# Prefetch of the output projection's operands during the last head's matmuls, with reassigned staging slots

A Trainium2 kernel in Tile, reviewed for correctness before it was run.

## The reference

~~~python
import jax, jax.numpy as jnp
from jax import lax
import numpy as np
D_MODEL = 1024
BATCH = 1
SEQ = 1024
DEPTH = 1
N_MIXERS = 2
N_HGRN_LAYERS = (DEPTH + N_MIXERS - 1) // N_MIXERS
N_ATTN_LAYERS = (DEPTH - 1 + N_MIXERS - 1) // N_MIXERS
HGRN_HEAD_DIM = 128
HGRN_HEADS = D_MODEL // HGRN_HEAD_DIM
HGRN_CHUNK = 64
ATTN_HEADS = 16
ATTN_HEAD_DIM = D_MODEL // ATTN_HEADS
DILATED_GROUPS = ((128, 1), (512, 4), (2048, 16))
N_GROUPS = len(DILATED_GROUPS)
ATTN_BLOCK = 128
MLP_HIDDEN = 4 * D_MODEL
NORM_EPS = 1e-6
kernel_name = "hybrid_hgrn2_dilated_attn_trunk"
def _rmsnorm(x, gain):
    xf = x.astype(jnp.float32)
    y = xf * lax.rsqrt(jnp.mean(xf * xf, axis=-1, keepdims=True) + NORM_EPS)
    return (y * gain.astype(jnp.float32)).astype(x.dtype)
def _hgrn2_chunk_scan(q, k, v, log_f):
    b, s, h, dk = q.shape
    dv = v.shape[-1]
    nc = s // HGRN_CHUNK
    def to_chunks(t):
        return t.reshape(b, nc, HGRN_CHUNK, h, t.shape[-1]).transpose(1, 0, 3, 2, 4)
    causal = jnp.tril(jnp.ones((HGRN_CHUNK, HGRN_CHUNK), dtype=bool))
    def step(state, inp):
        qi, ki, vi, gi = inp
        cum = jnp.cumsum(gi, axis=2)
        o_inter = jnp.einsum('bhtk,bhkv->bhtv', qi * jnp.exp(cum), state)
        diff = cum[:, :, :, None, :] - cum[:, :, None, :, :]
        decay = jnp.exp(jnp.where(causal[:, :, None], diff, -jnp.inf))
        scores = jnp.einsum('bhtk,bhtsk,bhsk->bhts', qi, decay, ki)
        o_intra = jnp.einsum('bhts,bhsv->bhtv', scores, vi)
        last = cum[:, :, -1:, :]
        k_dec = ki * jnp.exp(last - cum)
        new_state = (jnp.exp(last[:, :, 0, :])[..., None] * state
                     + jnp.einsum('bhsk,bhsv->bhkv', k_dec, vi))
        return new_state, o_inter + o_intra
    init = jnp.zeros((b, h, dk, dv), jnp.float32)
    _, o = lax.scan(step, init, (to_chunks(q), to_chunks(k), to_chunks(v), to_chunks(log_f)))
    return o.transpose(1, 0, 3, 2, 4).reshape(b, s, h, dv)
def _hgrn2_mixer(h, w_in, lower_bound, out_norm, w_out):
    b, s, _ = h.shape
    proj = h @ w_in
    q, f, i, g = jnp.split(proj, 4, axis=-1)
    ff = f.astype(jnp.float32)
    lb = lower_bound.astype(jnp.float32)
    log_f = jnp.logaddexp(jnp.log(lb), jnp.log1p(-lb) + jax.nn.log_sigmoid(ff))
    k = (1.0 - lb) * jax.nn.sigmoid(-ff)
    qf = jax.nn.silu(q.astype(jnp.float32)) * (HGRN_HEAD_DIM ** -0.5)
    heads = lambda t: t.reshape(b, s, HGRN_HEADS, HGRN_HEAD_DIM)
    o = _hgrn2_chunk_scan(heads(qf), heads(k), heads(i.astype(jnp.float32)), heads(log_f))
    o = o * lax.rsqrt(jnp.mean(o * o, axis=-1, keepdims=True) + NORM_EPS)
    o = o.reshape(b, s, D_MODEL) * out_norm.astype(jnp.float32) * jax.nn.silu(g.astype(jnp.float32))
    return o.astype(h.dtype) @ w_out
def _banded_causal_attention(q, k, v, reach):
    n, l, h, dh = q.shape
    blk = ATTN_BLOCK
    nb = -(-l // blk)
    lp = nb * blk
    qb = jnp.pad(q, ((0, 0), (0, lp - l), (0, 0), (0, 0))).reshape(n, nb, blk, h, dh)
    pad_kv = ((0, 0), (blk, lp - l), (0, 0), (0, 0))
    kp = jnp.pad(k, pad_kv).reshape(n, nb + 1, blk, h, dh)
    vp = jnp.pad(v, pad_kv).reshape(n, nb + 1, blk, h, dh)
    kb = jnp.concatenate([kp[:, :-1], kp[:, 1:]], axis=2)
    vb = jnp.concatenate([vp[:, :-1], vp[:, 1:]], axis=2)
    bidx = jnp.arange(nb)[:, None, None]
    qpos = bidx * blk + jnp.arange(blk)[None, :, None]
    kpos = (bidx - 1) * blk + jnp.arange(2 * blk)[None, None, :]
    dist = qpos - kpos
    mask = (kpos >= 0) & (dist >= 0) & (dist <= reach)
    s = jnp.einsum('nbqhd,nbkhd->nbhqk', qb, kb).astype(jnp.float32) * (dh ** -0.5)
    s = jnp.where(mask[None, :, None], s, -jnp.inf)
    lse = jax.nn.logsumexp(s, axis=-1)
    p = jnp.exp(s - lse[..., None])
    o = jnp.einsum('nbhqk,nbkhd->nbqhd', p.astype(v.dtype), vb).astype(jnp.float32)
    o = o.reshape(n, lp, h, dh)[:, :l]
    lse = lse.transpose(0, 1, 3, 2).reshape(n, lp, h)[:, :l]
    return o, lse
def _dilated_group(q, k, v, dilation, reach):
    b, s, h, dh = q.shape
    l = s // dilation
    def split(t):
        return t.reshape(b, l, dilation, h, dh).transpose(0, 2, 1, 3, 4).reshape(b * dilation, l, h, dh)
    o, lse = _banded_causal_attention(split(q), split(k), split(v), reach)
    o = o.reshape(b, dilation, l, h, dh).transpose(0, 2, 1, 3, 4).reshape(b, s, h, dh)
    lse = lse.reshape(b, dilation, l, h).transpose(0, 2, 1, 3).reshape(b, s, h)
    return o, lse
def _dilated_attention_mixer(h, w_qkv, w_out):
    b, s, _ = h.shape
    proj = (h @ w_qkv).reshape(b, s, N_GROUPS, 3, ATTN_HEADS, ATTN_HEAD_DIM)
    outs, lses = [], []
    for g, (window, dilation) in enumerate(DILATED_GROUPS):
        o, lse = _dilated_group(proj[:, :, g, 0], proj[:, :, g, 1], proj[:, :, g, 2],
                                dilation, window // dilation)
        outs.append(o)
        lses.append(lse)
    weights = jax.nn.softmax(jnp.stack(lses, axis=0), axis=0)
    o = jnp.sum(weights[..., None] * jnp.stack(outs, axis=0), axis=0)
    return o.reshape(b, s, D_MODEL).astype(h.dtype) @ w_out
def _squared_relu_mlp(h, w1, w2):
    a = jax.nn.relu(h @ w1)
    return (a * a) @ w2
def setup_inputs(seed: int = 0) -> dict:
    key = jax.random.key(seed)
    ks = jax.random.split(key, 13)
    nrm = lambda k, shape: jax.random.normal(k, shape, jnp.float32)
    d = D_MODEL
    return {
        "x": nrm(ks[0], (BATCH, SEQ, d)),
        "norm_mix": 1.0 + 0.02 * nrm(ks[1], (DEPTH, d)),
        "norm_mlp": 1.0 + 0.02 * nrm(ks[2], (DEPTH, d)),
        "norm_final": 1.0 + 0.02 * nrm(ks[3], (d,)),
        "hgrn_w_in": nrm(ks[4], (N_HGRN_LAYERS, d, 4 * d)) * d ** -0.5,
        "hgrn_lower_bound": 0.5 * nrm(ks[5], (N_HGRN_LAYERS, d)),
        "hgrn_out_norm": 1.0 + 0.02 * nrm(ks[6], (N_HGRN_LAYERS, d)),
        "hgrn_w_out": nrm(ks[7], (N_HGRN_LAYERS, d, d)) * d ** -0.5,
        "attn_w_qkv": nrm(ks[8], (N_ATTN_LAYERS, d, N_GROUPS * 3 * d)) * d ** -0.5,
        "attn_w_out": nrm(ks[9], (N_ATTN_LAYERS, d, d)) * d ** -0.5,
        "mlp_w1": nrm(ks[10], (DEPTH, d, MLP_HIDDEN)) * d ** -0.5,
        "mlp_w2": nrm(ks[11], (DEPTH, MLP_HIDDEN, d)) * MLP_HIDDEN ** -0.5,
    }
def reference(x, norm_mix, norm_mlp, norm_final, hgrn_w_in, hgrn_lower_bound, hgrn_out_norm,
              hgrn_w_out, attn_w_qkv, attn_w_out, mlp_w1, mlp_w2):
    lb_all = jnp.cumsum(jax.nn.softmax(hgrn_lower_bound.astype(jnp.float32), axis=0), axis=0)
    lb_all = lb_all - lb_all[0]
    for layer in range(DEPTH):
        j = layer // N_MIXERS
        h = _rmsnorm(x, norm_mix[layer])
        if layer % N_MIXERS == 0:
            mix = _hgrn2_mixer(h, hgrn_w_in[j], lb_all[j], hgrn_out_norm[j], hgrn_w_out[j])
        else:
            mix = _dilated_attention_mixer(h, attn_w_qkv[j], attn_w_out[j])
        x = x + mix
        x = x + _squared_relu_mlp(_rmsnorm(x, norm_mlp[layer]), mlp_w1[layer], mlp_w2[layer])
    return _rmsnorm(x, norm_final)
_drawn_inputs = setup_inputs
def setup_inputs(seed=0):
    import zlib
    import numpy as np
    out = dict(_drawn_inputs(seed))
    spreads = {}
    factors = {'norm_mix': 3.256, 'norm_mlp': 10.342, 'norm_final': 9.034, 'hgrn_out_norm': 4.951}
    for name, (base, spread) in spreads.items():
        noise = np.random.default_rng([zlib.crc32(name.encode()), seed]).standard_normal(out[name].shape)
        drawn = base * np.exp(spread * noise) if base else spread * noise
        out[name] = __import__('jax').numpy.asarray(drawn.astype(out[name].dtype))
    for name, factor in factors.items():
        out[name] = (out[name] * factor).astype(out[name].dtype)
    return out
~~~

## The kernel before

This version passed the check below.

Parts that the change does not touch are left out, as marked.

~~~python
from contextlib import ExitStack
import concourse.bass as bass
import concourse.tile as tile
from concourse import mybir
from concourse._compat import with_exitstack
from concourse.masks import make_identity
F32 = mybir.dt.float32
F32R = mybir.dt.float32r
U8 = mybir.dt.uint8
AF = mybir.ActivationFunctionType
ALU = mybir.AluOpType
AX = mybir.AxisListType
PSUM = bass.MemoryType.PSUM
P = 128
D = 1024
T = 1024
NH = 8
NC = T // P
KB = D // P
HID = 4096
NHB = HID // P
NU = NHB // 4
EPS = 1e-6
LEVELS = (1, 2, 4, 8, 16, 32, 64)
LEAF = 32
SPACING = 1730.0
LAST_SPACING = 1800.0
AHEAD = 6
WARM = 60
@with_exitstack
def trunk(ctx: ExitStack, tc: tile.TileContext, x, gains, masks, gfin, w_in, w_out, w1, w2, out):
    nc = tc.nc
    pool = ctx.enter_context(tc.tile_pool(name="keep", bufs=1))
    dram = ctx.enter_context(tc.tile_pool(name="dram", bufs=1, space=bass.MemoryType.DRAM))
    dp = ctx.enter_context(tc.tile_pool(name="right", bufs=1, side="right"))
    psum = ctx.enter_context(tc.tile_pool(name="psum", bufs=4, space=PSUM))
    E = mybir.EngineType
# ... lines 38 to 41 left out
    ident = pool.tile([P, P], F32, name="ident")
    make_identity(nc, ident)
    gn = pool.tile([P, 4, 8], F32, name="gn")
    mk = pool.tile([P, 8, LEAF], U8, name="mk")
    neghalf = pool.tile([P, 8], F32, name="neghalf")
    nc.gpsimd.memset(neghalf, -0.5)
    def mslot(i, shape, name, dt=F32):
        return pool.tile(shape, dt, name=name, tag=f"m{i}")
    def hslot(half, kb, name):
        return pool.tile([P, 2, 512], F32R, name=name, tag=f"hT{half}{kb}")
    def dslot(i, shape, name, dt=F32):
        return dp.tile(shape, dt, name=name, tag=f"d{i}")
    hc = {}
    R = {}
    SUMS = {"t1": (0, 0), "t3": (1, 0), "t2": (1, 2), "t4": (0, 2)}
    def block_sums():
        for k in range(2):
            nc.vector.tensor_tensor(R[0, k], R[0, k], R[1, k], ALU.subtract)
        for k in range(2):
            nc.vector.tensor_tensor(R[1, k], R[1, 2 + k], R[1, k], ALU.subtract)
        for k in range(2):
            nc.vector.scalar_tensor_tensor(R[1, 2 + k], R[0, k], -1.0, R[1, 2 + k], op0=ALU.mult, op1=ALU.subtract)
        for k in range(2):
            nc.vector.scalar_tensor_tensor(R[0, 2 + k], R[1, 2 + k], -1.0, R[0, 2 + k], op0=ALU.mult, op1=ALU.subtract)
    def split_sum(n):
        half, k0 = SUMS[n]
        for kb in range(4):
            r = R[half, k0 + kb // 2][:, kb % 2]
            if n == "t4":
                t = hslot(1, kb, f"ht4{kb}")
            else:
                t = dslot(("t1", "t2", "t3").index(n) * 4 + kb, [P, 2, 512], f"h{n}{kb}", F32R)
            hc[n, kb] = t
            nc.scalar.activation(t[:, 0], r, AF.Copy)
            nc.vector.tensor_tensor(t[:, 1], r, t[:, 0].bitcast(F32), ALU.subtract)
    xs = [dslot(tb, [P, D], f"x{tb}") for tb in range(NC)]
    def load_x(tb):
        nc.sync.dma_start(xs[tb], x[tb * P:(tb + 1) * P, :])
    def rstd_of(ss, eps, width, tag):
        r = pool.tile([P, width], F32, name=f"rs_{tag}", tag=f"rs{width}", bufs=8 if width == 1 else 2)
        nc.gpsimd.tensor_scalar(r, ss, eps, None, op0=ALU.add)
        nc.gpsimd.tensor_tensor(r, r, neghalf[:, :width], ALU.pow)
        return r
    warm = psum.tile([P, 512], F32, name="warm", tag="d")
    for _ in range(WARM):
        nc.tensor.transpose(warm[:, :P], ident, ident)
    PLAIN = 2
    ORDER = (("X", "a", "B11"), ("Z", "b", "B21"), ("X", "s2", "t2"), ("Y", "s1", "t1"),
             ("X", "s3", "t3"), ("Y", "s4", "B22"), ("X", "d", "t4"))
    jobs = [(n, m) for n in range(2 * NH) for m in ("abcd" if n < PLAIN else ("a", "b", "s1", "s2", "s3", "s4", "d"))]
    index = {j: i for i, j in enumerate(jobs)}
    raws = {}
    split = {}
    def load_raw(n):
        if n < 2 * NH:
            two = [mslot(2 * (n % 2) + i, [P, 2, 512], f"raw{n}{i}") for i in range(2)]
            for i in range(2):
                nc.sync.dma_start(two[i], w_in[n, i])
            raws[n] = {"a": two[0][:, 0], "c": two[0][:, 1], "b": two[1][:, 0], "d": two[1][:, 1]}
    def add(out_, a, b):
        nc.vector.tensor_tensor(out_, a, b, ALU.add)
    def ensure(count):
        while len(split) < min(count, len(jobs)):
            i = len(split)
            n, m = jobs[i]
            r = raws[n]
            if m == "s1":
                add(r["a"], r["a"], r["c"])
                add(r["c"], r["c"], r["d"])
            if m == "s2":
                add(r["c"], r["a"], r["d"])
            if m == "s4":
                add(r["c"], r["c"], r["b"])
            src = r[{"s1": "c", "s2": "c", "s4": "c", "s3": "a"}.get(m, m)]
            w = mslot(4 + i % 8, [P, 2, 512], f"w{n}{m}", F32R)
            step = P if i < 1 else 512
            for c in range(0, 512, step):
                o = slice(c, c + step)
                nc.scalar.activation(w[:, 0, o], src[:, o], AF.Copy)
                nc.vector.tensor_tensor(w[:, 1, o], src[:, o], w[:, 0, o].bitcast(F32), ALU.subtract)
            split[i] = w
            if m == "d":
                load_raw(n + 2)
    def weight(n, m):
        i = index[n, m]
        ensure(i + 1)
        return split[i]
    def norm_stats(src, tb, scratch):
        ss = pool.tile([P, 1], F32, name=f"ss{tb}", tag="ss", bufs=8)
        nc.scalar.activation(scratch, src, AF.Square, scale=D ** -0.5, accum_out=ss)
        return rstd_of(ss, EPS, 1, f"n{tb}")
    def norm_scale(hn, src, r, on_act=False):
        if on_act:
            nc.scalar.activation(hn, src, AF.Copy, scale=r[:, 0:1])
        else:
            nc.vector.tensor_scalar(hn, src, r[:, 0:1], None, op0=ALU.mult)
    BLOCKS = (("B11", "B21"), ("B12", "B22"))
    def transposed(which, half, kb, hn):
        ps = psum.tile([P, 4, P], F32, name=f"tr{which}{half}{kb}", tag="s")
        for j in range(4):
            nc.tensor.transpose(ps[:, j, :], hn[j][:, kb * P:(kb + 1) * P], ident)
        name = BLOCKS[half][kb // 4]
        t = hc[name, kb % 4] = hslot(half, kb, f"h{which}{name}{kb}")
        return ps.rearrange("p a b -> p (a b)"), gn[:, which, kb:kb + 1], t
    hooks = []
# ... lines 147 to 158 left out
    def next_unit():
        u = units[0]
        if isinstance(u, tuple) and u not in complete:
            return False
        units.pop(0)
# ... lines 164 to 166 left out
    def pump(ns):
        owed[0] += ns
        while units and owed[0] >= spacing[0] and next_unit():
            owed[0] -= spacing[0]
        owed[0] = min(owed[0], spacing[0])
    def pass_unit(h, step):
        while h >= 0 and (h, step) not in passed:
            next_unit()
    def drain_units(left=0):
# ... lines 176 to 178 left out
    z_d = [dram.tile([P, T], F32, name=f"zd{h}") for h in range(NH - 1)]
    with tc.tile_pool(name="scan", bufs=1) as sp:
        for tb in range(4):
            load_x(tb)
        nc.scalar.dma_start(gn, gains)
        load_raw(0)
        for tb in range(4, NC):
            load_x(tb)
        load_raw(1)
        mf = sp.tile([P, 8, LEAF], F32, name="mf", tag="e", bufs=2)
        nc.scalar.dma_start(mf, masks)
        Ac = sp.tile([P, NC, LEAF], F32, name="Ac")
        lb = pool.tile([P, 8], F32, name="lb")
        lo = pool.tile([P, 8], F32, name="lbe")
        nc.vector.tensor_tensor(lb, gn[:, 3, :], gn[:, 3, :], ALU.subtract)
        nc.scalar.activation(lb, lb, AF.Exp)
        nc.vector.reciprocal(lo, lb)
        nc.vector.tensor_tensor(lo, lb, lo, ALU.mult)
        nc.vector.tensor_tensor(lb, lo, lo, ALU.subtract)
        omlb = pool.tile([P, 8], F32, name="omlb")
        nc.vector.tensor_scalar(omlb, lb, -1.0, 1.0, op0=ALU.mult, op1=ALU.add)
        qs = pool.tile([P, 8], F32, name="qs")
        nc.vector.tensor_scalar(qs, omlb, P ** -0.5, None, op0=ALU.mult)
        gz = pool.tile([P, 8], F32, name="gz")
        nc.vector.tensor_scalar(gz, gn[:, 2, :], -P ** 0.5, None, op0=ALU.mult)
        junk = sp.tile([P, D], F32, name="junk", tag="vT")
# ... lines 205 to 212 left out
        def value(half, k):
            shape, name = [P, 2, 512], f"R{half}{k}"
            if (half, k) in ((0, 0), (0, 1), (1, 0)):
                return dslot(8 + 2 * half + k, shape, name)
            tag = {(1, 1): "AT", (0, 2): "kt", (0, 3): "S", (1, 2): "oz", (1, 3): "v"}[half, k]
            return sp.tile(shape, F32, name=name, tag=tag)
        def transposes_1(half):
            def one(kb):
                flat, g, t = transposed(0, half, kb, xs[4 * half:4 * half + 4])
                nc.scalar.activation(t[:, 0], flat, AF.Copy, scale=g)
                nc.vector.scalar_tensor_tensor(t[:, 1], flat, g, t[:, 0].bitcast(F32), op0=ALU.mult, op1=ALU.subtract)
                if kb % 2 == 0:
                    R[half, kb // 2] = value(half, kb // 2)
# ... lines 226 to 230 left out
        for _ in range(3):
            hook()
        hooks += [lambda tb=tb: stats_1(tb) for tb in range(4, NC)]
        hooks += [lambda tb=tb: norm_scale(xs[tb], xs[tb], rs[tb]) for tb in range(4, NC)]
        hooks += [lambda: None] * 3 + transposes_1(1)
        def halves(a, m):
            return a.rearrange("p (n two m) -> p n two m", two=2, m=m)
        def carry_q(q, f, m):
            n = T // (2 * m)
# ... lines 240 to 253 left out
        def tiles(h, tl, *names):
            for n in names:
                if n not in tl:
                    pass_unit(h - shapes[n][1], "all" if n == "q" else n)
                    tl[n] = sp.tile(shapes[n][0], F32, name=f"{n}{h}", tag=n, bufs=shapes[n][1])
        def part(h, name):
            return sp.tile([P, 512], F32, name=f"{name}{h}", tag="e", bufs=2)
        HALF = [slice(0, 512), slice(512, 1024)]
        def q_part(h, tl, first, src):
            tiles(h, tl, "q", "qd")
            qd = tl["qd"][:, first // LEAF:(first + src.shape[1]) // LEAF, :LEAF]
            pv = src.rearrange("p (n l) -> p n l", l=LEAF)
            nc.scalar.activation(qd, pv, AF.Sigmoid)
            nc.vector.scalar_tensor_tensor(qd, qd, qs[:, h:h + 1], pv, op0=ALU.mult, op1=ALU.mult)
        def f_half(h, tl, half, src, sign):
            tiles(h, tl, "k", "f")
            f, k = tl["f"][:, HALF[half]], tl["k"][:, HALF[half]]
            nc.scalar.activation(f, src, AF.Sigmoid, scale=sign)
            nc.scalar.activation(k, src, AF.Sigmoid, scale=-sign)
        def f_bound(h, f):
            nc.vector.tensor_scalar(f, f, omlb[:, h:h + 1], lb[:, h:h + 1], op0=ALU.mult, op1=ALU.add)
        def g_half(h, tl, half, src, sign):
            tiles(h, tl, "sg")
            sig = part(h, f"sig{half}")
            sg = tl["sg"][:, HALF[half]]
            nc.scalar.activation(sig, src, AF.Sigmoid, scale=sign)
            if sign > 0:
                nc.vector.scalar_tensor_tensor(sg, src, -1.0, sig, op0=ALU.mult, op1=ALU.mult)
            else:
                nc.vector.tensor_tensor(sg, sig, src, ALU.mult)
        def plain_pair(h, tl, j, half):
            for r in range(2):
                p_ = psum.tile([P, 512], F32, name=f"pp{h}{j}{half}{r}", tag="d")
                for k in range(2):
                    w = weight(2 * h + j, "abcd"[2 * r + k])
                    for kb in range(4):
# ... lines 290 to 293 left out
                        if kb == 2 or (j, half, r, k) == (0, 0, 0, 0):
                            i = index[2 * h + j, "abcd"[2 * r + k]]
                            ensure(min(i + 3, 4 * PLAIN) if half == 0 else i + 4)
                        pump(650.0)
                if (j, r) == (0, 0):
                    q_part(h, tl, 512 * half, p_)
                elif j == 0:
                    f_half(h, tl, half, p_, 1.0)
                    f_bound(h, tl["f"][:, HALF[half]])
                elif r == 0:
                    tiles(h, tl, "vT")
                    nc.scalar.activation(tl["vT"][:, HALF[half]], p_, AF.Copy)
                else:
                    g_half(h, tl, half, p_, 1.0)
        def pair(h, tl, j):
            n = 2 * h + j
            bank = {}
            for i, (b, m, src) in enumerate(ORDER):
                first = b not in bank
                if first:
                    bank[b] = psum.tile([P, 512], F32, name=f"p{b}{n}", tag="d")
                p_ = bank[b]
                w = weight(n, m)
                for kb in range(4):
                    c = slice(kb * P, (kb + 1) * P)
                    t = hc[src, kb]
                    split_mm(p_, w[:, 0, c], w[:, 1, c], t[:, 0], t[:, 1], first and kb == 0, kb == 3,
                             skip_group_check=True)
                    if kb == 1:
                        ensure(index[n, m] + AHEAD)
                    pump(650.0)
                if m in ("a", "s2", "s4", "b"):
                    name = "q" if j == 0 else "vT"
                    tiles(h, tl, name)
                    half = int(m in ("s2", "s4"))
                    dst = tl[name][:, HALF[half]]
                    if m in ("a", "s2"):
                        nc.scalar.activation(dst, p_, AF.Copy)
                    else:
                        add(dst, dst, p_)
                        if j == 0 and half:
                            q_part(h, tl, 0, tl["q"])
                elif m == "s1":
                    e = part(h, f"e{j}")
                    nc.scalar.activation(e, p_, AF.Copy)
                elif m == "s3":
                    add(e, e, p_)
                    (f_half, g_half)[j](h, tl, 1, e, -1.0)
                else:
                    (f_half, g_half)[j](h, tl, 0, p_, -1.0)
                    if j == 0:
                        f_bound(h, tl["f"])
        def prefixes(tl):
            q, f, qd = tl["q"], tl["f"], tl["qd"]
            qb = q.rearrange("p (n l) -> p n l", l=LEAF)
            nc.vector.tensor_tensor(qb, qd[:, :, :LEAF], f.rearrange("p (n l) -> p n l", l=LEAF), ALU.mult)
            nc.scalar.activation(qd[:, :, 32:48], qb[:, :, 1::2], AF.Copy)
            carry_q(q, f, 1)
            q4 = q.rearrange("p (n b j) -> p n b j", b=8, j=4)
            f4 = f.rearrange("p (n b j) -> p n b j", b=8, j=4)
            x1 = qd[:, :, 48:64].rearrange("p n (b j) -> p n b j", j=2)
            x0 = qd[:, :, 64:80].rearrange("p n (b j) -> p n b j", j=2)
            nc.scalar.activation(x1, q4[:, :, :, 2:4], AF.Copy)
            nc.vector.tensor_tensor(x0, q4[:, :, :, 2:4], f4[:, :, :, 1:2].to_broadcast([P, 32, 8, 2]), ALU.mult)
        def scan_units(h, tl):
            q, k, f = tl["q"], tl["k"], tl["f"]
            st = {}
            def free(*names):
                passed.update((h, n) for n in names)
            def small():
                pss = []
                for g in range(2):
                    ps = psum.tile([P, 4, 80], F32, name=f"lv{h}_0_{g}", tag="s")
                    pss.append(ps)
# ... lines 368 to 386 left out
            def prefixes_2():
                qe = st["qe"] = sp.tile([P, T // LEAF, 80], F32, name=f"qe{h}", tag="qd", bufs=1)
                q8 = q.rearrange("p (n b j) -> p n b j", b=4, j=8)
                nc.scalar.activation(qe[:, :, :16].rearrange("p n (b j) -> p n b j", j=4), q8[:, :, :, 4:8], AF.Copy)
                carry_q(q, f, 4)
                q16, f16 = (a.rearrange("p (n b j) -> p n b j", b=2, j=16) for a in (q, f))
                x1, x0 = (qe[:, :, c:c + 16].rearrange("p n (b j) -> p n b j", j=8) for c in (16, 32))
                nc.scalar.activation(x1, q16[:, :, :, 8:16], AF.Copy)
                nc.vector.tensor_tensor(x0, q16[:, :, :, 8:16], f16[:, :, :, 7:8].to_broadcast([P, 32, 2, 8]), ALU.mult)
            def middle():
                ps = psum.tile([P, NC, 48], F32, name=f"lv{h}_4", tag="s")
# ... lines 398 to 403 left out
                carry(8)
                for i, j, lo in ((4, 4, 0), (5, 8, 16), (6, 8, 32)):
                    odd = [a.rearrange("p c (b two j) -> p c b two j", two=2, j=j)[:, :, :, 1, :]
                           for a in (Ac, mk[:, i:i + 1, :])]
                    pv = ps[:, :, lo:lo + 16].rearrange("p c (b j) -> p c b j", j=j)
                    nc.vector.copy_predicated(odd[0], odd[1].to_broadcast([P, NC, 16 // j, j]), pv)
                free("qd")
            def leaf(m, i):
                def run():
                    ps = psum.tile([P, NC, LEAF], F32, name=f"lv{h}_{m}", tag="s")
                    for c in range(NC):
                        for b in range(P // LEAF):
                            s = slice(c * P + b * LEAF, c * P + (b + 1) * LEAF)
                            nc.tensor.matmul(ps[b * LEAF:(b + 1) * LEAF, c, :], k[:, s], q[:, s],
                                             start=True, stop=True)
                    carry(m)
                    nc.vector.copy_predicated(Ac, mk[:, i:i + 1, :].to_broadcast([P, NC, LEAF]), ps)
                    if m == LEAF // 2:
                        for b in range(P // LEAF):
                            r = slice(b * LEAF, (b + 1) * LEAF)
                            nc.scalar.activation(AT[r, :, r], Ac[r, :, :], AF.Copy)
                return run
            def carry(m):
                carry_q(q, f, m)
                carry_k(k, f, m)
                if m == 64:
                    tot = st["tot"] = sp.tile([P, NC], F32, name=f"tot{h}", tag="tot", bufs=2)
                    fv = halves(f, m)
                    nc.vector.tensor_tensor(tot, fv[:, :, 0, m - 1], fv[:, :, 1, m - 1], ALU.mult)
                else:
                    carry_f(f, m)
            def big(m):
                def run():
                    ps = psum.tile([P, NC // 2, m], F32, name=f"lv{h}_{m}", tag="s")
                    for c in range(NC):
                        for s0 in range(0, P, 2 * m):
                            s = slice(c * P + s0, c * P + s0 + m)
# ... lines 441 to 443 left out
                    for s0 in range(0, P, 2 * m):
                        for par in range(2):
                            nc.scalar.activation(AT[s0:s0 + m, par::2, s0 + m:s0 + 2 * m],
                                                 ps[s0 + m * par:s0 + m * (par + 1)], AF.Copy)
                    carry(m)
                return run
            def kt():
                t = st["kt"] = sp.tile([P, NC - 1, P], F32, name=f"kt{h}", tag="kt")
                for g in range(2):
                    ps = psum.tile([P, 4, P], F32, name=f"kt{h}{g}", tag="s")
                    for j in range(4):
                        c = 4 * g + j
                        if c < NC - 1:
                            nc.tensor.transpose(ps[:, j, :], k[:, c * P:(c + 1) * P], ident)
                    n = 4 - g
                    nc.scalar.activation(t[:, 4 * g:4 * g + n, :], ps[:, :n, :], AF.Copy)
                free("k", "f")
            def vt():
                v = st["v"] = sp.tile([P, NC, P], F32, name=f"v{h}", tag="v")
                for g in range(2):
                    ps = psum.tile([P, 4, P], F32, name=f"vt{h}{g}", tag="s")
                    for j in range(4):
                        c = 4 * g + j
                        nc.tensor.transpose(ps[:, j, :], tl["vT"][:, c * P:(c + 1) * P], ident)
                    nc.scalar.activation(v[:, 4 * g:4 * g + 4, :], ps, AF.Copy)
                free("vT")
            def kv():
                S = st["S"] = sp.tile([P, NC - 1, P], F32, name=f"S{h}", tag="S")
                v = st["v"]
                for g in range(2):
                    ps = psum.tile([P, 4, P], F32, name=f"kv{h}{g}", tag="s")
# ... lines 475 to 478 left out
                    for j in range(n):
                        c = 4 * g + j
                        if c == 0:
                            nc.vector.tensor_copy(S[:, 0, :], ps[:, 0, :])
                        else:
                            nc.vector.scalar_tensor_tensor(S[:, c, :], S[:, c - 1, :], st["tot"][:, c:c + 1],
                                                           ps[:, j, :], op0=ALU.mult, op1=ALU.add)
            def o_unit():
                v = st["v"]
                z = st["z"] = sp.tile([P, NC, P], F32, name=f"z{h}", tag="oz")
                ss = sp.tile([P, NC], F32, name=f"zs{h}", tag="zs", bufs=2)
                st["o"] = []
                for g in range(2):
                    ps = psum.tile([P, 4, P], F32, name=f"o{h}{g}", tag="s")
# ... lines 493 to 499 left out
                    for j in range(4):
                        c = 4 * g + j
                        nc.scalar.activation(z[:, c, :], ps[:, j, :], AF.Square, accum_out=ss[:, c:c + 1])
                st["r"] = rstd_of(ss, P * EPS, NC, f"z{h}")
                free("all")
            def z_unit():
                for c in range(NC):
                    nc.scalar.activation(st["z"][:, c, :], st["o"][c // 4][:, c % 4, :], AF.Copy,
                                         scale=st["r"][:, c:c + 1])
            def zt():
                z = tl["sg"]
                for a in range(2):
                    ps = psum.tile([P, 4, P], F32, name=f"zt{h}{a}", tag="s")
                    for j in range(4):
                        nc.tensor.transpose(ps[:, j, :], st["z"][:, 4 * a + j, :], ident)
                    o = HALF[a]
                    nc.vector.scalar_tensor_tensor(z[:, o], ps.rearrange("p a b -> p (a b)"), gz[:, h:h + 1], z[:, o],
                                                   op0=ALU.mult, op1=ALU.mult)
                    if h < NH - 1:
                        nc.sync.dma_start(z_d[h][:, o], z[:, o])
                free("sg")
            return ([None] * (6 if h == 0 else 3) + [small, None, None] + [middle, None, leaf(16, 7)]
                    + [big(32), big(64), None, kt, ("values", h), vt, kv, None, o_unit, z_unit, None, zt])
        heads = {0: {}}
        tl = heads[0]
        plain_pair(0, tl, 0, 0)
        plain_pair(0, tl, 1, 0)
        while hooks:
            hook()
        in_order.close()
        block_sums()
        for n in ("t1", "t3", "t2"):
            split_sum(n)
        AT = sp.tile([P, NC, P], F32, name="AT", tag="AT")
        nc.gpsimd.memset(AT, 0.0)
        plain_pair(0, tl, 0, 1)
        prefixes(tl)
        units.extend(scan_units(0, tl))
        plain_pair(0, tl, 1, 1)
        split_sum("t4")
        complete.add(("values", 0))
        for h in range(1, NH):
            tl = heads[h] = {}
            pair(h, tl, 0)
            prefixes(tl)
            units.extend(scan_units(h, tl))
            if h == NH - 1:
                spacing[0] = LAST_SPACING
            pair(h, tl, 1)
            complete.add(("values", h))
        zh, wo = {}, {}
        items = [("z", half, h) for half in (0,) for h in range(NH - 1)] + [("w", 0, h) for h in range(NH)]
        items += [("z", 1, h) for h in range(NH - 1)] + [("w", 1, h) for h in range(NH)]
        item_no = [0]
        def place(what, half, h):
            if what == "z":
                return hslot(half, (h, (h + 4) % 8)[half], f"zh{half}{h}")
            return dslot((h, (8, 9, 10, 11, 0, 1, 2, 3)[h])[half], [P, 2, 512], f"wo{half}{h}", F32R)
        def split_value(t, src):
            nc.scalar.activation(t[:, 0], src, AF.Copy)
            nc.vector.tensor_tensor(t[:, 1], src, t[:, 0].bitcast(F32), ALU.subtract)
        def fetch(what, half, lo, hi):
            for h0 in range(lo, hi, 2):
                raw = mslot(item_no[0] % 4, [P, 2, 512], f"i{what}{half}{h0}")
                item_no[0] += 1
                for i in range(min(2, hi - h0)):
                    h = h0 + i
                    src = z_d[h][:, HALF[half]] if what == "z" else w_out[h * P:(h + 1) * P, HALF[half]]
                    nc.sync.dma_start(raw[:, i], src)
                for i in range(min(2, hi - h0)):
                    h = h0 + i
                    t = (zh if what == "z" else wo)[half, h] = place(what, half, h)
                    split_value(t, raw[:, i])
        xs = [mslot(4 + tb, [P, D], f"xr{tb}") for tb in range(NC)]
        def proj_out(tbs, dh, hs, after=None):
            o = HALF[dh]
            for tb in tbs:
                c = slice(tb % 4 * P, (tb % 4 + 1) * P)
                p_ = psum.tile([P, 512], F32, name=f"op{dh}{tb}{hs[0]}", tag="d")
                for i, h in enumerate(hs):
                    z, w = zh[tb // 4, h], wo[dh, h]
                    split_mm(p_, z[:, 0, c], z[:, 1, c], w[:, 0, o0], w[:, 1, o0], i == 0, i == len(hs) - 1)
                    pump(650.0)
                add(xs[tb][:, o], xs[tb][:, o], p_)
                if after:
                    after(tb)
        o0 = slice(0, 512)
        A, B = range(NC // 2), range(NC // 2, NC)
        last = NH - 1
        fetch("z", 0, 0, last)
        fetch("w", 0, 0, last)
        for tb in range(NC):
            load_x(tb)
        proj_out(A, 0, range(last))
        fetch("z", 1, 0, last)
        fetch("w", 0, last, NH)
        proj_out(B, 0, range(last))
        fetch("w", 1, 0, 4)
        drain_units()
        for half in range(2):
            t = zh[half, last] = place("z", half, last)
            split_value(t, heads[last]["sg"][:, HALF[half]])
        proj_out(A, 0, (last,))
        proj_out(B, 0, (last,))
        fetch("w", 1, 4, NH)
    SEQ = (("X", "a", "B11"), ("Y", "s1", "t1"), ("X", "s2", "t2"), ("Y", "s4", "B22"),
           ("X", "s3", "t3"), ("Z", "b", "B21"), ("X", "d", "t4"))
    NS = len(SEQ)
    BANK = {"X": "d", "Y": "s", "Z": "s"}
    cp = ctx.enter_context(tc.tile_pool(name="mlp", bufs=1, reuse_waits="tile"))
    x1 = [dram.tile([P, D], F32, name=f"xd{tb}") for tb in range(NC)]
    act_d = {(n, u): dram.tile([P, 2, 512], F32, name=f"ad{n}{u}") for _, _, n in SEQ for u in range(NU)}
    def slot(k, shape, name, dt=F32):
        return cp.tile(shape, dt, name=name, tag=f"c{k}")
    raw_no = [0]
    raw = {}
    def raw_tile(name):
        k = raw_no[0] % 9
        raw_no[0] += 1
        if k < 2:
            return mslot(k, [P, D], name)
        return slot((12, 13, 14, 8, 9, 10, 11)[k - 2], [P, D], name)
    def load_w1(u, blocks):
        for m in blocks:
            t = raw[m, u] = raw_tile(f"u{m}{u}")
            nc.sync.dma_start(t, w1[u, "abcd".index(m)])
    w_no = [0]
    def split_w(src, name):
        k = 2 + 2 * (w_no[0] % 5)
        w_no[0] += 1
        hi, lo = mslot(k, [P, D], f"{name}h", F32R), mslot(k + 1, [P, D], f"{name}l", F32R)
        nc.scalar.activation(hi, src, AF.Copy)
        nc.vector.tensor_tensor(lo, src, hi.bitcast(F32), ALU.subtract)
        return hi, lo
    def first_sums(r, u, s3):
        s = r["s3", u] = s3
        add(s, r["a", u], r["c", u])
        add(r["c", u], r["c", u], r["d", u])
    def block_sum(r, m, u):
        if m in ("s2", "s4"):
            add(r["c", u], r["c", u], r[{"s2": "a", "s4": "b"}[m], u])
        return r["c" if m in ("s1", "s2", "s4") else m, u]
    load_w1(0, "abcd")
    hm = [slot(tb, [P, D], f"hm{tb}") for tb in range(4)]
# ... lines 644 to 646 left out
    def transposes_2(half, hn):
        def one(kb):
# ... lines 649 to 651 left out
            r = R[half, kb // 2][:, kb % 2]
            nc.scalar.activation(r, flat, AF.Copy, scale=g)
            if kb % 2:
                nc.scalar.activation(t[:, 0], r, AF.Copy)
            else:
                nc.vector.tensor_copy(t[:, 0], r)
            nc.vector.tensor_tensor(t[:, 1], r, t[:, 0].bitcast(F32), ALU.subtract)
        return [lambda kb=kb: one(kb) for kb in range(KB)]
    def norm_first(tb):
        nc.sync.dma_start(x1[tb], xs[tb])
        rs[tb] = norm_stats(xs[tb], 8 + tb, hm[tb])
        if tb in (1, 2):
            norm_scale(hm[tb - 1], xs[tb - 1], rs[tb - 1], True)
        if tb == 3:
            norm_scale(hm[2], xs[2], rs[2])
            w0["a"] = split_w(raw["a", 0], "wa0")
            norm_scale(hm[3], xs[3], rs[3])
            w0["b"] = split_w(raw["b", 0], "wb0")
    def norm_second(tb):
        nc.sync.dma_start(x1[tb], xs[tb])
        rs[tb] = norm_stats(xs[tb], 8 + tb, junk)
        for _ in range((0, 2, 3, 3)[tb - 4]):
            hook()
    order_all(E.SP)
    proj_out(A, 1, range(NH), norm_first)
    hooks += transposes_2(0, hm)
    proj_out(B, 1, range(NH), norm_second)
    while hooks:
        hook()
# ... lines 681 to 683 left out
    def act_tile(n, u):
        return slot({"e11": u % 2, "e22": 2, "e12": 3, "e21": 4 if u else 13, "t1": 5, "t2": 6, "t4": 7}[n], [P, 2, 512], f"{n}{u}")
    def square(t):
        nc.scalar.activation(t, t, AF.Square)
# ... lines 688 to 690 left out
    def store(n, u, t):
        nc.sync.dma_start(act_d[n, u], t)
    def combos_1(u, e):
        t1 = e["t1"] = act_tile("t1", u)
        nc.vector.tensor_tensor(t1, e["e11"], e["e12"], ALU.subtract)
        store("t1", u, t1)
        nc.vector.tensor_tensor(e["e12"], e["e22"], e["e12"], ALU.subtract)
        store("t3", u, e["e12"])
        t2 = e["t2"] = act_tile("t2", u)
        nc.vector.scalar_tensor_tensor(t2, t1, -1.0, e["e22"], op0=ALU.mult, op1=ALU.subtract)
        store("t2", u, t2)
    def combos_2(u, e):
        t4 = act_tile("t4", u)
        nc.vector.scalar_tensor_tensor(t4, e["t2"], -1.0, e["e21"], op0=ALU.mult, op1=ALU.subtract)
        store("t4", u, t4)
    def plain_mm(i, half):
        pss = [psum.tile([P, 512], F32, name=f"pl{i}{half}{p}", tag="d") for p in range(2)]
# ... lines 708 to 723 left out
    hooks += transposes_2(1, hn)
    w0["c"] = split_w(raw["c", 0], "wc0")
    hooks.insert(4, lambda: w0.update(d=split_w(raw["d", 0], "wd0")))
    c11 = plain_mm(0, 0)
    while hooks:
# ... lines 729 to 742 left out
    LOOK = 2
    ws, sides, raw2 = {}, {}, {}
    acts_in = {}
    def load_act(k):
        if k < len(steps) and steps[k][0] == 2:
            u, n = steps[k][1], steps[k][5]
            t = acts_in[k] = slot((8, 9, 13)[k % 3], [P, 2, 512], f"ai{k}")
            nc.sync.dma_start(t, act_d[n, u])
    def load_w2(m, u):
        v = u % 4
        tag = {"a": f"hT0{v}", "c": f"hT1{4 + v}", "d": f"hT0{4 + v}", "b": f"hT1{v}"}[m]
        t = raw2[m, u] = pool.tile([P, D], F32, name=f"v{m}{u}", tag=tag)
        nc.sync.dma_start(t, w2[u, "abcd".index(m)])
    def prep(k):
        if k >= len(steps) or k in ws:
            return
        which, u, v, _, m, n = steps[k]
        if which == 1:
            if m == "s1":
                first_sums(raw, u, raw_tile(f"us3{u}"))
            ws[k] = split_w(block_sum(raw, m, u), f"w{m}{u}")
            return
        x = acts_in.pop(k)
        j = (k - first_2) % 5
        if j == 2:
            hi, lo = (mslot(i, [P, 2, 512], f"a{i}{k}", F32R) for i in range(2))
        else:
            pair = ((14, 12), (10, 11), None, (0, 1), (2, 3))[j]
            hi, lo = (slot(c, [P, 2, 512], f"a{i}{k}", F32R) for i, c in enumerate(pair))
        nc.scalar.activation(hi, x, AF.Copy)
        nc.vector.tensor_tensor(lo, x, hi.bitcast(F32), ALU.subtract)
# ... lines 774 to 810 left out
    GOES = {"a": (0, 0, ALU.add), "s1": (1, 1, ALU.subtract), "s2": (1, 0, ALU.add), "s4": (1, 0, ALU.add),
            "s3": (1, 1, ALU.subtract), "b": (0, 0, ALU.add), "d": (0, 1, ALU.subtract)}
    def load_acc(tb):
        t = acc[tb] = dp.tile([P, D], F32, name=f"acc{tb}", tag=f"d{tb}")
        nc.sync.dma_start(t, x1[tb])
    def fs(name):
        return pool.tile([P, 1], F32, name=name, tag="fs", bufs=12)
    def out_tile(tb):
        return dp.tile([P, D], F32, name=f"ot{tb}", tag=f"d{9 + tb % 3}")
# ... lines 820 to 855 left out
    for k, (which, u, v, s, m, n) in enumerate(steps):
        first = m in ("a", "s1", "b")
        ending = which == 2 and u >= 4
        if first and v == 0:
            banks[s] = [psum.tile([P, 512], F32, name=f"m{which}{s}{u}{p}", tag=BANK[s]) for p in range(2 * which)]
# ... lines 861 to 880 left out
        if (u, m) == (4, "a"):
            gf = dp.tile([P, D], F32, name="gf", tag="d8")
# ... lines 883 to 914 left out
def kernel(**inputs):
# ... lines 916 to 941 left out
    args = [nc.dram_tensor(f"in_{k}", a.shape, mybir.dt.from_np(a.dtype), kind="ExternalInput").ap()
            for k, a in arrays.items()]
    args.append(nc.dram_tensor("out", (T, D), F32, kind="ExternalOutput").ap())
# ... lines 945 to 949 left out
~~~

## The change

The change starts loading and splitting the first half of the stored head outputs and of `w_out` while the last projection pair is still on the tensor engine, so that the output projection need not wait for them. The weight-split slots are permuted through `PLACES` so that the slots freed early in that pair can serve as staging buffers. `fetch` now takes explicit staging slots, and the residual `x` tiles are reloaded as soon as the pair is traced.

~~~diff
--- before.py
+++ after.py
@@ -89,8 +89,9 @@
     ORDER = (("X", "a", "B11"), ("Z", "b", "B21"), ("X", "s2", "t2"), ("Y", "s1", "t1"),
              ("X", "s3", "t3"), ("Y", "s4", "B22"), ("X", "d", "t4"))
     jobs = [(n, m) for n in range(2 * NH) for m in ("abcd" if n < PLAIN else ("a", "b", "s1", "s2", "s3", "s4", "d"))]
     index = {j: i for i, j in enumerate(jobs)}
+    PLACES = (6, 7, 8, 9, 10, 4, 11, 5)
     raws = {}
     split = {}
     def load_raw(n):
         if n < 2 * NH:
@@ -112,9 +113,9 @@
                 add(r["c"], r["a"], r["d"])
             if m == "s4":
                 add(r["c"], r["c"], r["b"])
             src = r[{"s1": "c", "s2": "c", "s4": "c", "s3": "a"}.get(m, m)]
-            w = mslot(4 + i % 8, [P, 2, 512], f"w{n}{m}", F32R)
+            w = mslot(PLACES[i % 8], [P, 2, 512], f"w{n}{m}", F32R)
             step = P if i < 1 else 512
             for c in range(0, 512, step):
                 o = slice(c, c + step)
                 nc.scalar.activation(w[:, 0, o], src[:, o], AF.Copy)
@@ -342,8 +343,10 @@
                 else:
                     (f_half, g_half)[j](h, tl, 0, p_, -1.0)
                     if j == 0:
                         f_bound(h, tl["f"])
+                if (h, j) == (last, 1) and m in LEFT:
+                    fetch(*LEFT[m])
         def prefixes(tl):
             q, f, qd = tl["q"], tl["f"], tl["qd"]
             qb = q.rearrange("p (n l) -> p n l", l=LEAF)
             nc.vector.tensor_tensor(qb, qd[:, :, :LEAF], f.rearrange("p (n l) -> p n l", l=LEAF), ALU.mult)
@@ -519,8 +522,29 @@
                         nc.sync.dma_start(z_d[h][:, o], z[:, o])
                 free("sg")
             return ([None] * (6 if h == 0 else 3) + [small, None, None] + [middle, None, leaf(16, 7)]
                     + [big(32), big(64), None, kt, ("values", h), vt, kv, None, o_unit, z_unit, None, zt])
+        zh, wo = {}, {}
+        last = NH - 1
+        def place(what, half, h):
+            if what == "z":
+                return hslot(half, (h, (h + 4) % 8)[half], f"zh{half}{h}")
+            return dslot((h, (8, 9, 10, 11, 0, 1, 2, 3)[h])[half], [P, 2, 512], f"wo{half}{h}", F32R)
+        def split_value(t, src):
+            nc.scalar.activation(t[:, 0], src, AF.Copy)
+            nc.vector.tensor_tensor(t[:, 1], src, t[:, 0].bitcast(F32), ALU.subtract)
+        def fetch(what, half, heads_, places):
+            for h0, m in zip(heads_[::2], places):
+                raw = mslot(m, [P, 2, 512], f"i{what}{half}{h0}")
+                two = range(h0, min(h0 + 2, heads_[-1] + 1))
+                for h in two:
+                    src = z_d[h][:, HALF[half]] if what == "z" else w_out[h * P:(h + 1) * P, HALF[half]]
+                    nc.sync.dma_start(raw[:, h - h0], src)
+                for h in two:
+                    t = (zh if what == "z" else wo)[half, h] = place(what, half, h)
+                    split_value(t, raw[:, h - h0])
+        LEFT = {"b": ("z", 0, range(last), (0, 1, 8, 9)), "s2": ("w", 0, range(4), (10, 11)),
+                "s1": ("w", 0, range(4, last), (0, 1))}
         heads = {0: {}}
         tl = heads[0]
         plain_pair(0, tl, 0, 0)
         plain_pair(0, tl, 1, 0)
@@ -546,32 +570,11 @@
             if h == NH - 1:
                 spacing[0] = LAST_SPACING
             pair(h, tl, 1)
             complete.add(("values", h))
-        zh, wo = {}, {}
-        items = [("z", half, h) for half in (0,) for h in range(NH - 1)] + [("w", 0, h) for h in range(NH)]
-        items += [("z", 1, h) for h in range(NH - 1)] + [("w", 1, h) for h in range(NH)]
-        item_no = [0]
-        def place(what, half, h):
-            if what == "z":
-                return hslot(half, (h, (h + 4) % 8)[half], f"zh{half}{h}")
-            return dslot((h, (8, 9, 10, 11, 0, 1, 2, 3)[h])[half], [P, 2, 512], f"wo{half}{h}", F32R)
-        def split_value(t, src):
-            nc.scalar.activation(t[:, 0], src, AF.Copy)
-            nc.vector.tensor_tensor(t[:, 1], src, t[:, 0].bitcast(F32), ALU.subtract)
-        def fetch(what, half, lo, hi):
-            for h0 in range(lo, hi, 2):
-                raw = mslot(item_no[0] % 4, [P, 2, 512], f"i{what}{half}{h0}")
-                item_no[0] += 1
-                for i in range(min(2, hi - h0)):
-                    h = h0 + i
-                    src = z_d[h][:, HALF[half]] if what == "z" else w_out[h * P:(h + 1) * P, HALF[half]]
-                    nc.sync.dma_start(raw[:, i], src)
-                for i in range(min(2, hi - h0)):
-                    h = h0 + i
-                    t = (zh if what == "z" else wo)[half, h] = place(what, half, h)
-                    split_value(t, raw[:, i])
         xs = [mslot(4 + tb, [P, D], f"xr{tb}") for tb in range(NC)]
+        for tb in range(NC):
+            load_x(tb)
         def proj_out(tbs, dh, hs, after=None):
             o = HALF[dh]
             for tb in tbs:
                 c = slice(tb % 4 * P, (tb % 4 + 1) * P)
@@ -584,25 +587,20 @@
                 if after:
                     after(tb)
         o0 = slice(0, 512)
         A, B = range(NC // 2), range(NC // 2, NC)
-        last = NH - 1
-        fetch("z", 0, 0, last)
-        fetch("w", 0, 0, last)
-        for tb in range(NC):
-            load_x(tb)
         proj_out(A, 0, range(last))
-        fetch("z", 1, 0, last)
-        fetch("w", 0, last, NH)
+        fetch("z", 1, range(last), (2, 3, 0, 1))
+        fetch("w", 0, range(last, NH), (2,))
         proj_out(B, 0, range(last))
-        fetch("w", 1, 0, 4)
+        fetch("w", 1, range(4), (3, 0))
         drain_units()
         for half in range(2):
             t = zh[half, last] = place("z", half, last)
             split_value(t, heads[last]["sg"][:, HALF[half]])
         proj_out(A, 0, (last,))
         proj_out(B, 0, (last,))
-        fetch("w", 1, 4, NH)
+        fetch("w", 1, range(4, NH), (1, 2))
     SEQ = (("X", "a", "B11"), ("Y", "s1", "t1"), ("X", "s2", "t2"), ("Y", "s4", "B22"),
            ("X", "s3", "t3"), ("Z", "b", "B21"), ("X", "d", "t4"))
     NS = len(SEQ)
     BANK = {"X": "d", "Y": "s", "Z": "s"}
~~~

## The check

The check is the build for the chip, then a run in the instruction-level simulator with its race detector on. The run must end, and the outputs must be finite and agree with the reference within bounds. The ways it can end:

A. it passes
B. a data race: two accesses to the same memory (SBUF, PSUM or DRAM) that nothing orders, a PSUM bank conflict among them
C. a semaphore race: a wait that different increments can meet, or an increment or clear that is not ordered with a wait and can change what the wait sees
D. deadlock or hang: instructions wait on each other for ever, whether the build finds the cycle, the simulator stops, or the run times out
E. NaN or inf turns up in an output or on the way
F. wrong values: finite, but they differ from the reference by more than the check allows
G. a read of memory that was never written or still holds another tile's data, or an access out of bounds
H. the build refuses the kernel: no space, an operand or instruction that the hardware rules do not allow, or a check of the builder such as low-precision accumulation
I. the chip stops the program with an error

## The review, before the run

**Weight slots.** `PLACES` is a permutation of 4..11, so the reuse distance stays at eight jobs. There are 8 + 14·7 = 106 jobs, and n = 15 owns jobs 99..105. These land on a→m9, b→m10, s1→m4, s2→m11, s3→m5, s4→m6, d→m7; m8 holds job 98, the `d` of n = 14. At step `b`, `ensure(100 + 6)` has already traced every split. The raws of n = 14 (m0, m1) are dead by then, because `load_raw(16)` does nothing. Staging z in 0, 1, 8, 9 after `b` and w in 10, 11 after `s2` is therefore free of live data. Safe.

**Destinations of z, half 0.** hT00..hT06 hold B11 and B21, whose last readers are steps `a` and `b`. Safe.

**Destinations of w, half 0.** After `s2`, heads 0..3 go to d0..d3. Those are the t1 slots, and `ORDER` reads t1 in `s1`, the step after. The new first write must wait for matmuls that come later in the code. The `s1` matmuls need only splits and banks traced earlier, and other ready work may be reordered past the blocked split, so there is no data cycle. It still leans on the scheduler. Heads 4..6 go to d4..d6, the t2 slots, already finished.

**Later fetches.** Slots (2,3,0,1), (2), (3,0) and (1,2) each follow their previous readers. `zip(heads_[::2], places)` has matching lengths, and `min(h0 + 2, heads_[-1] + 1)` gives the right odd tail. The `xr` tiles take m4..m11 after the staging tiles. `load_x` sees the rebound `xs`. `last`, `LEFT` and `fetch` are defined before `pair` runs.

**Source of z: the place that deserves the least trust.** The fetch after `b` reads `z_d[0]` to `z_d[6]`. `z_d[6]` is written only by head 6's `zt`, a unit traced by `pump`. Reads and writes are ordered as traced, so `zt` must have been popped by then.

- Each head h ≥ 1 has 21 units, ending `kv, None, o_unit, z_unit, None, zt`.
- A pair makes 28 pumps of 650, or 18200 per pair and 36400 per head. 21·1730 = 36330, so the queue neither catches up nor drains.
- Head 0 has 24 units. Its second value pair starts with `owed` at the cap of 1730 and pops 7.
- In pair(1,0), 7 more pop by `s3`. If `k` and `f` have one buffer, `pass_unit` forces two more (through `kt`). Three more then pop, leaving `[None, o_unit, z_unit, None, zt]`. Without forcing, seven remain.
- Each later head repeats this pattern with 70 more owed. At the start of pair(7,1) the same five units of head 6 remain, with `owed` at 1340.
- Spacing is now 1800. Step `a`: 3940 pops two, leaving 340. Step `b`: 2940 pops one, leaving 1140. `None` and `zt` of head 6 are still queued when `fetch("z", 0, range(last), ...)` runs.
- `zt` pops only at the fourth block of `s2`.

The DMA for iz06 is thus traced before any write to `zd6`. No read-after-write edge exists; the later store at most gets a write-after-read edge. The old code fetched after the whole pair, when `zt` had long been popped.

`pass_unit` would close this gap only through `sg`, and that call comes at `s3`, after `b`. One buffer for `q` would also force head 6 along in pair(7,0). However, `q` lives until `o_unit`, and the pacing fits two buffers. The buffer counts in `shapes` are not shown, which is the remaining doubt.

**Symptom.** A tile has no slot before its first write, so reading `zd6` is a read of never-written memory. It could instead surface as NaN from the simulator's fill, or as a scheduling deadlock if the read waits for a slot.

**Other points.** PSUM allocation is untouched: X, Z and Y still rotate through four `d` banks. The numerics of the splits are unchanged. No semaphores are hand-written.

A 0.16, B 0.02, C 0.01, D 0.14, E 0.16, F 0.03, G 0.44, H 0.03, I 0.01

Forecast: G.

## The result

The version produced NaN or inf.

~~~text
NonfiniteError: zd6_154 has 65536 nan elements, 100%
~~~

## The repair

A later version passed the same check. Against the failing version:

~~~diff
--- before.py
+++ after.py
@@ -536,20 +536,20 @@
             for h0, m in zip(heads_[::2], places):
                 raw = mslot(m, [P, 2, 512], f"i{what}{half}{h0}")
                 two = range(h0, min(h0 + 2, heads_[-1] + 1))
                 for h in two:
                     src = z_d[h][:, HALF[half]] if what == "z" else w_out[h * P:(h + 1) * P, HALF[half]]
                     nc.sync.dma_start(raw[:, h - h0], src)
                 for h in two:
                     t = (zh if what == "z" else wo)[half, h] = place(what, half, h)
                     split_value(t, raw[:, h - h0])
-        LEFT = {"b": ("z", 0, range(last), (0, 1, 8, 9)), "s2": ("w", 0, range(4), (10, 11)),
-                "s1": ("w", 0, range(4, last), (0, 1))}
+        LEFT = {"b": ("z", 0, range(last - 1), (0, 1, 8)), "s2": ("w", 0, range(4), (10, 11)),
+                "s1": ("w", 0, range(4, last), (0, 1)), "s3": ("z", 0, range(last - 1, last), (9,))}
         heads = {0: {}}
         tl = heads[0]
         plain_pair(0, tl, 0, 0)
         plain_pair(0, tl, 1, 0)
         while hooks:
             hook()
         in_order.close()
         block_sums()
         for n in ("t1", "t3", "t2"):
~~~

## Why

**The fault.** The new hook in `pair`, `if (h, j) == (last, 1) and m in LEFT:`, calls `fetch` after step `b` of the last pair. The entry `"b": ("z", 0, range(last), (0, 1, 8, 9))` covers heads 0 to 6, since `last = NH - 1` is 7. Its last trip traces a DMA out of `z_d[6][:, HALF[0]]`.

The only writer of that DRAM tile is `nc.sync.dma_start(z_d[h][:, o], z[:, o])`, inside head 6's `zt`. That closure is not traced where it is defined. It sits in `units` and is traced only when it is popped; in the printed code `pump` and `pass_unit` do this through `next_unit`, and the body of `drain_units` is left out.

Dependencies follow the order in which accesses are traced. A read traced before its writer gets no read-after-write edge. The later store can only be made to wait for the read.

**The arithmetic.** Each head after head 0 queues 21 units, and `zt` is the last. A head's two pairs make 56 calls of `pump(650.0)`, or 36400, against 21·1730 = 36330, so the queue stays behind by a nearly constant amount.

By the review's count, head 6 enters its successor's second pair with `[None, o_unit, z_unit, None, zt]` left and 1340 owed. Spacing is then 1800. Step `a` brings 3940 and pops two, and step `b` brings 2940 and pops one. `None` and `zt` remain when the fetch is traced. In `s2`, 1140 plus four times 650 pops both, `zt` at the fourth block.

This count rests partly on lines that are left out: the start values, part of `next_unit`, and `shapes`.

**The message.** Half of `zd6` is 128·512 = 65536 elements, exactly the number reported, and all are NaN. That is one half-tile read before any store, filled by the simulator. The build accepted the read of an unwritten DRAM tile, and the simulator showed it as values.

**The repair.** Two edits do the work. `range(last - 1)` takes head 6 out of the fetch at `b`, and `"s3": ("z", 0, range(last - 1, last), (9,))` traces it after `s3`. Staging slot 9 and the destination chosen by `place` are the same as before, so for head 6 only the place in the trace moves.

At `s3` the call `(f_half, g_half)[j](h, tl, 1, e, -1.0)` comes before the hook. `g_half` calls `tiles(h, tl, "sg")`, which runs `pass_unit(h - shapes[n][1], "sg")`. If `sg` has one buffer, this pops whatever is still queued of head 6's units, through `free("sg")`, which stands after both stores. The buffer count is not shown. By the review's pacing count `zt` is popped in `s2` anyway, before `s3`. Either way the read follows the write in the trace and Tile orders the two.

This cures the fault: the right data is read, and no check is bypassed.

**What has nothing to do with it.** Heads 0 to 5 are still fetched at `b`, so their `zt` units were traced in time. `PLACES`, the `w` fetches after `s2` and `s1`, the early `load_x` and the later explicit slots all stand in the version that passed.

**Not settled.** Whether `pass_unit` or the pacing supplies the order in the repaired version is not shown.

## On a chip

Yes: by the code, nothing makes the load of `z_d[6]` wait for its store, so the projection of tokens 0 to 511 would take whatever HBM held there as head 6's output. No printed skill page describes a guard against reading unwritten HBM, so silent wrong values would be expected (not run on a chip).

## The review in hindsight

The review named the cause and the place but chose another letter. The deciding step was to treat `zt` as a queued unit and count pops: "`None` and `zt` of head 6 are still queued when `fetch("z", 0, range(last), ...)` runs." Its remark that `pass_unit` would close the gap only through `sg`, at `s3`, is where the repair puts the read.

The slip is in the symptom. It said: "A tile has no slot before its first write, so reading `zd6` is a read of never-written memory." The memory was indeed never written, because no store to `zd6` is traced before the read, not for want of a slot; and the letter was wrong, with 0.44 on G against 0.16 on E.

The code pointed the other way. Each `zd{h}` is a separately named tile in a DRAM pool with `bufs=1`. No earlier tile owns its bytes, so the refusal for another tile's data cannot apply. What the result shows is the simulator's NaN fill, which appears here as a non-finite value in the data read.

The doubt about `d0` to `d3` being refilled before `s1` reads `t1` was unfounded as a fault: the passing version keeps that order.

## What to carry to other kernels

When a load is moved earlier in a kernel that defers work through a queue of closures, find the point where the writer is traced, not where it is defined, and count the pops up to the new load. Tile orders a read only after writes already traced; here the early read of a DRAM tile built without complaint and showed up as NaN in the simulator. Place such a load after a call that forces the writer out of the queue, or check the pacing with numbers for the last item, which has the least slack.
